# A change to a kernel

A Trainium2 kernel in Tile for eight cores. Each change is traced through the code before it is run; then its result is given, and at the end why.

## The inputs

From the reference program:

~~~python
D_MODEL = 1024
BATCH = 1
SEQ = 1024
DEPTH = 1
D_PLE = 256
CONV_WIDTH = 4
NORM_EPS = 1e-6
RG_WIDTH = D_MODEL // 2
RG_BLOCKS = 8
RG_BLOCK = RG_WIDTH // RG_BLOCKS
RG_C = 8.0
GDN_HEADS = 8
GDN_DK = 128
GDN_DV = 128
GDN_KEY = GDN_HEADS * GDN_DK
GDN_VAL = GDN_HEADS * GDN_DV
GDN_CHUNK = 64
S5_WIDTH = D_MODEL // 2
S5_GROUP = 16
S5_GROUPS = S5_WIDTH // S5_GROUP
S5_STATE = 64
D_MIX = RG_WIDTH + GDN_VAL + S5_WIDTH
N_IN = 2 * RG_WIDTH + 2 * GDN_KEY + 2 * GDN_VAL + 2 * GDN_HEADS + 2 * S5_WIDTH
kernel_name = 'hymba_style_rglru_gdn_s5_hybrid'
_first_inputs = setup_float32
_narrow_inputs = setup_float32
~~~

The reference program's inputs, by name, type and shape, before any split over the cores:

~~~text
x: bfloat16 [1, 1024, 1024]
p: bfloat16 [1, 1, 1024, 256]
norm_g: bfloat16 [1, 1024]
w_in: bfloat16 [1, 1024, 6160]
rg_conv_w: bfloat16 [1, 4, 512]
rg_conv_b: bfloat16 [1, 512]
rg_w_a: bfloat16 [1, 8, 64, 64]
rg_b_a: bfloat16 [1, 512]
rg_w_x: bfloat16 [1, 8, 64, 64]
rg_b_x: bfloat16 [1, 512]
rg_lambda: bfloat16 [1, 512]
gdn_conv_w: bfloat16 [1, 4, 3072]
gdn_a_log: bfloat16 [1, 8]
gdn_dt_bias: bfloat16 [1, 8]
gdn_norm_g: bfloat16 [1, 128]
s5_a_re: bfloat16 [1, 32, 64]
s5_a_im: bfloat16 [1, 32, 64]
s5_b_re: bfloat16 [1, 32, 64, 16]
s5_b_im: bfloat16 [1, 32, 64, 16]
s5_c_re: bfloat16 [1, 32, 16, 64]
s5_c_im: bfloat16 [1, 32, 16, 64]
s5_d: bfloat16 [1, 512]
s5_log_dt: bfloat16 [1, 32]
s5_w_glu: bfloat16 [1, 512, 512]
s5_b_glu: bfloat16 [1, 512]
w_out: bfloat16 [1, 2048, 1024]
ple_norm_g: bfloat16 [1, 1024]
ple_w_gate: bfloat16 [1, 1024, 1024]
ple_w_proj: bfloat16 [1, 256, 1024]
final_norm_g: bfloat16 [1024]
~~~

## The kernel

This version passes the check below. Parts that the changes do not touch are left out, as marked.

~~~python
import numpy as np
import concourse.bass as bass
from concourse import mybir
from concourse.kernels.custom_comms.mesh import tile_mesh_allgather_device, tile_mesh_alltoall_device
F32 = mybir.dt.float32
BF = mybir.dt.bfloat16
FH = mybir.dt.float16
ACT = mybir.ActivationFunctionType
OP = mybir.AluOpType
ALL = [list(range(8))]
CORES = ("core_a", "core_b", "hbm")
EPS = 1e-6
TWO_PI = 6.283185
def input_shard_spec():
    c = CORES
    return {
        "p": (None, None, c, None),
        "rg_conv_w": (None, None, c),
        "rg_conv_b": (None, c),
        "rg_w_a": (None, c, None, None),
        "rg_b_a": (None, c),
        "rg_w_x": (None, c, None, None),
        "rg_b_x": (None, c),
        "rg_lambda": (None, c),
        "gdn_a_log": (None, c),
        "gdn_dt_bias": (None, c),
        "s5_a_re": (None, c, None),
        "s5_a_im": (None, c, None),
        "s5_b_re": (None, c, None, None),
        "s5_b_im": (None, c, None, None),
        "s5_c_re": (None, c, None, None),
        "s5_c_im": (None, c, None, None),
        "s5_d": (None, c),
        "s5_log_dt": (None, c),
    }
def _consts():
    P = np.arange(128)
    loc = P % 64
    j64 = np.arange(64)
    cols = {}
    cols["ident"] = np.eye(128)
    cols["ctab"] = np.repeat(np.arange(128)[None], 128, 0).astype(float)
    cols["jtab"] = np.repeat(np.arange(9)[None], 128, 0).astype(float)
    sel = np.zeros((128, 256))
    for pr in range(2):
        for m in range(128):
            sel[2 * pr + m // 64, pr * 128 + m] = 1
    cols["sel"] = sel
    cols["i2"] = (loc[:, None] == j64[None, :]).astype(float)
    cols["lgt"] = (P[:, None] > P[None, :]).astype(float)
    cols["ucum"] = (P[:, None] <= P[None, :]).astype(float)
    cols["neg"] = np.where(P[:, None] <= P[None, :], 0.0, -30000.0)
    cols["ones"] = np.ones((128, 128))
    lv = []
    for b in (1, 2, 4, 8, 16, 32):
        j, i = loc[:, None], j64[None, :]
        lv.append(((i // (2 * b)) == (j // (2 * b))) & ((i // b) % 2 == 1) & ((j // b) % 2 == 0))
    cols["lev"] = np.concatenate(lv, 1).astype(float)
    E = np.zeros((128, 4, 240))
    for g in range(4):
        for c in range(16):
            E[64 + 16 * g + c, g, 112 + c] = 1
    cols["esel"] = E.reshape(128, -1)
    F = np.zeros((128, 8, 112))
    for t in range(8):
        for c in range(16):
            F[16 * t + c, t, 48 + c] = 0.5
    cols["fsel"] = F.reshape(128, -1)
    off, o, arr = {}, 0, []
    for k, v in cols.items():
        off[k] = (o, v.shape[1])
        o += v.shape[1]
        arr.append(v)
    return np.ascontiguousarray(np.concatenate(arr, 1).astype(np.float16)), off
def kernel(tc, ins, outs):
    nc = tc.nc
    V, S, G, T = nc.vector, nc.scalar, nc.gpsimd, nc.tensor
    pid = nc.partition_id()
    carr, coff = _consts()
    cdram = nc.inline_tensor(carr, name="consts")
    out = outs[0]
    with (
        tc.tile_pool(name="cst", bufs=1) as cst,
        tc.tile_pool(name="wk", bufs=2) as wk,
        tc.psum_pool(name="ps", bufs=4) as pp,
    ):
        _n = [0]
        def sb(shape, dt, name, tag=None):
            return cst.tile(shape, dt, name=name, tag=tag or name)
        def wt(shape, dt, tag, bufs=2):
            _n[0] += 1
            return wk.tile(shape, dt, name=f"{tag}_{_n[0]}", tag=tag, bufs=bufs)
        def ps(shape, tag="pa"):
            _n[0] += 1
            return pp.tile(shape, F32, name=f"ps_{_n[0]}", tag=tag, bufs={"pa": 4, "pb": 2, "pc": 2}[tag])
        with tc.block(schedule_with_timeline_sim=True):
            cc = sb([128, carr.shape[1]], FH, "cc")
            def C(name, a=0, b=None):
                o, w = coff[name]
                return cc[:, o + a : o + (w if b is None else b)]
            def bc(ap, shape):
                return ap.to_broadcast(shape)
            ident = C("ident")
            ones1 = C("ones")[0:1, :]
            x_own = sb([128, 1024], BF, "x_own")
            pA = sb([16, 128], BF, "pA")
            pG = sb([12, 128], BF, "pG")
            pS = sb([16, 128], BF, "pS")
            V.memset(pS[:], 0.0)
            ldt = sb([4, 1], BF, "ldt")
            gdp = sb([128, 2], BF, "gdp")
            bs = sb([128, 2, 2, 16], BF, "bs")
            cs = sb([16, 2, 4, 64], BF, "cs")
            wax = sb([64, 128], BF, "wax")
            gng = sb([128, 128], BF, "gng")
            fgb = sb([128, 1024], BF, "fgb")
            bgl = sb([1, 512], BF, "bgl")
            w_k = sb([128, 8, 130], BF, "w_k")
            wmx = sb([128, 512], BF, "wmx")
            V.memset(wmx[:], 0.0)
            w_sb = sb([128, 8, 512], BF, "w_sb", "w_sb")
            w_u = sb([128, 8, 128], BF, "w_u")
            w_rs = sb([128, 8, 1024], BF, "w_rs")
            w_glu = sb([128, 8, 512], BF, "w_glu")
            w_pj = sb([128, 2, 1024], BF, "w_pj")
            p_sb = sb([128, 256], BF, "p_sb")
            w_in = ins["w_in"][0].rearrange("(k p) n -> p k n", p=128)
            wo = ins["w_out"][0]
            gcw = ins["gdn_conv_w"][0]
            def w_load(eng, tile, dst, src, w):
                eng.dma_start(
                    out=tile[:, :, dst : dst + w], in_=w_in[:, :, bass.ds(pid * w + src, w)],
                    allow_slow_non_contiguous=True,
                )
            SY, AC, PL = nc.sync, nc.scalar, nc.gpsimd
            c0 = 521
            SY.dma_start(out=x_own[:], in_=ins["x"][0][bass.ds(pid * 128, 128), :])
            AC.dma_start(out=cc[:, 0:c0], in_=cdram[:, 0:c0])
            AC.dma_start(out=pA[0:8, :], in_=ins["norm_g"][0].rearrange("(k c) -> k c", c=128))
            AC.dma_start(out=pA[8:16, :], in_=ins["ple_norm_g"][0].rearrange("(k c) -> k c", c=128))
            AC.dma_start(out=ldt[:], in_=ins["s5_log_dt"][0][:, None])
            PL.dma_start(out=pS[0:2, :], in_=ins["s5_a_re"][0].rearrange("(a g) n -> a (g n)", a=2))
            PL.dma_start(out=pS[2:4, :], in_=ins["s5_a_im"][0].rearrange("(a g) n -> a (g n)", a=2))
            PL.dma_start(out=pS[11:12, 0:64], in_=ins["rg_lambda"][:, :])
            PL.dma_start(out=pS[4:8, 0:64], in_=ins["rg_conv_w"][0])
            PL.dma_start(out=pS[8:9, 0:64], in_=ins["rg_conv_b"][:, :])
            PL.dma_start(out=pS[9:10, 0:64], in_=ins["rg_b_a"][:, :])
            PL.dma_start(out=pS[10:11, 0:64], in_=ins["rg_b_x"][:, :])
            PL.dma_start(out=pS[12:16, 0:16], in_=ins["s5_d"][0].rearrange("(g c) -> g c", c=16))
            w_load(SY, w_k, 128, 5120, 1)
            w_load(SY, w_k, 129, 5128, 1)
            w_load(SY, w_k, 0, 2048, 128)
            for part in range(3):
                SY.dma_start(out=pG[4 * part : 4 * part + 4, :], in_=gcw[:, bass.ds(pid * 128 + part * 1024, 128)])
            w_load(SY, w_u, 64, 5136, 64)
            w_load(SY, w_u, 0, 0, 64)
            for i, nm in enumerate(("re", "im")):
                SY.dma_start(out=bs[:, i], in_=ins["s5_b_" + nm][0].rearrange("(a g) n c -> (g n) a c", a=2))
                SY.dma_start(out=cs[:, i], in_=ins["s5_c_" + nm][0].rearrange("g c n -> c g n"))
            SY.dma_start(out=gdp[:, 0:1], in_=ins["gdn_a_log"][0].partition_broadcast(128))
            SY.dma_start(out=gdp[:, 1:2], in_=ins["gdn_dt_bias"][0].partition_broadcast(128))
            SY.dma_start(out=cc[:, c0:], in_=cdram[:, c0:])
            SY.dma_start(out=wax[:, 0:64], in_=ins["rg_w_a"][0, 0])
            SY.dma_start(out=wax[:, 64:128], in_=ins["rg_w_x"][0, 0])
            SY.dma_start(out=gng[:], in_=ins["gdn_norm_g"][0].partition_broadcast(128))
            SY.dma_start(out=bgl[:], in_=ins["s5_b_glu"][:, :])
            expm = sb([128, 8], F32, "expm")
            V.memset(expm[:], -0.5)
            eulr = sb([128, 2], F32, "eulr")
            V.memset(eulr[:], float(np.e))
            def rsqrt(out_ap, in_ap, mul, eps, tag):
                w = in_ap.shape[1]
                t_ = wt([128, w], F32, tag)
                G.tensor_scalar(out=t_[:], in0=in_ap, scalar1=float(mul), scalar2=float(eps), op0=OP.mult, op1=OP.add)
                G.tensor_tensor(out=out_ap, in0=t_[:], in1=expm[:, 0:w], op=OP.pow)
            ssx = sb([128, 2], F32, "ssx")
            junk = sb([128, 1024], BF, "junk", "kt")
            V.scalar_tensor_tensor(out=junk[:], in0=x_own[:], scalar=1.0, in1=x_own[:], op0=OP.mult, op1=OP.mult, accum_out=ssx[:, 0:1])
            epst = sb([128, 1], F32, "epst")
            V.memset(epst[:], EPS)
            S.activation(out=ssx[:, 1:2], in_=ssx[:, 0:1], func=ACT.Sqrt, scale=1.0 / 1024, bias=epst[:])
            V.reciprocal(out=ssx[:, 1:2], in_=ssx[:, 1:2])
            dgx = sb([128, 128], BF, "dgx")
            V.tensor_scalar(out=dgx[:], in0=ident, scalar1=ssx[:, 1:2], scalar2=None, op0=OP.mult)
            pcA = sb([128, 16], F32, "pcA")
            pt = ps([128, 16])
            T.matmul(pt[:], pA[:], C("ident", 0, 16)[0:16, :], start=True, stop=True)
            V.tensor_copy(pcA[:], pt[:])
            hno = [sb([128, 4, 128], BF, f"hno{i}") for i in range(2)]
            hn = [sb([128, 8, 4, 128], BF, f"hn{i}") for i in range(2)]
            for hh in range(2):
                pt = ps([128, 4, 128])
                for k in range(4):
                    kk = hh * 4 + k
                    T.matmul(pt[:, k, :], x_own[:, kk * 128 : kk * 128 + 128], dgx[:], start=True, stop=True)
                V.tensor_tensor(out=hno[hh][:], in0=pt[:], in1=bc(pcA[:, hh * 4 : hh * 4 + 4][:, :, None], [128, 4, 128]), op=OP.mult)
                tile_mesh_allgather_device(
                    tc, hn[hh][:].rearrange("p r k t -> p r (k t)"), hno[hh][:].rearrange("p k t -> p (k t)"),
                    "R p f -> S p R f", replica_groups=ALL, stream=f"hn{hh}",
                )
            pw = ps([128, 512], "pb")
            for _ in range(4):
                T.matmul(pw[:], wmx[:, 0:128], wmx[:], start=True, stop=True)
            for _ in range(11):
                T.matmul(pw[:], hno[1][:, 0, :], hno[1][:].rearrange("p a b -> p (a b)"), start=True, stop=True)
            def gate(dst, src):
                V.tensor_copy(dst, src)
            gate(w_sb[0:1, 0, 0:512:64], hno[1][0:1, 0, 0:8])
            for dst, src, w in ((256, 512, 64), (320, 5648, 64), (128, 3072, 128), (0, 1024, 128), (384, 4096, 128)):
                w_load(SY, w_sb, dst, src, w)
            gate(p_sb[0:1, 0:1], hno[1][0:1, 0, 0:1])
            gate(w_pj[0:1, 0, 0:1], hno[1][0:1, 0, 0:1])
            gate(w_glu[64:65, 0, 0:1], hno[1][64:65, 0, 0:1])
            gate(w_rs[0:1, 0, 0:1], hno[1][0:1, 0, 0:1])
            gate(w_rs[64:65, 0, 0:1], hno[1][64:65, 0, 0:1])
            gate(fgb[0:1, 0:1], hno[1][0:1, 0, 0:1])
            SY.dma_start(out=p_sb[:], in_=ins["p"][0, 0])
            SY.dma_start(out=w_pj[:], in_=ins["ple_w_proj"][0].rearrange("(k p) n -> p k n", p=128))
            SY.dma_start(out=w_glu[64:128], in_=ins["s5_w_glu"][0].rearrange("(k p) n -> p k n", p=64))
            SY.dma_start(out=w_rs[0:64], in_=wo[0:512].rearrange("(k p) n -> p k n", p=64))
            SY.dma_start(out=w_rs[64:128], in_=wo[1536:2048].rearrange("(k p) n -> p k n", p=64))
            SY.dma_start(out=fgb[:], in_=ins["final_norm_g"][:].partition_broadcast(128))
            pcG = sb([128, 12], F32, "pcG")
            pt = ps([128, 12])
            T.matmul(pt[:], pG[:], C("ident", 0, 12)[0:12, :], start=True, stop=True)
            V.tensor_copy(pcG[:], pt[:])
            dconv = sb([128, 12, 128], BF, "dconv")
            for i in (4, 5, 6, 7, 0, 1, 2, 3, 8, 9, 10, 11):
                V.tensor_scalar(out=dconv[:, i, :], in0=ident, scalar1=pcG[:, i : i + 1], scalar2=0.5, op0=OP.mult, op1=OP.mult)
            pcS = sb([128, 16], F32, "pcS")
            pt = ps([128, 16], "pc")
            T.matmul(pt[:], pS[:], C("ident", 0, 16)[0:16, :], start=True, stop=True)
            V.tensor_copy(pcS[:], pt[:])
            lg = sb([128, 2], F32, "lg")
            pt = ps([128, 2], "pc")
            for pr in range(2):
                T.matmul(pt[:, pr : pr + 1], C("sel", pr * 128, pr * 128 + 128)[0:4, :], ldt[:], start=True, stop=True)
            dt_ = sb([128, 2], F32, "dt_")
            V.tensor_copy(lg[:], pt[:])
            G.tensor_tensor(out=dt_[:], in0=eulr[:], in1=lg[:], op=OP.pow)
            nea = sb([128, 1], F32, "nea")
            gdf = sb([128, 2], F32, "gdf")
            V.tensor_copy(gdf[:], gdp[:])
            G.tensor_tensor(out=nea[:], in0=eulr[:, 0:1], in1=gdf[:, 0:1], op=OP.pow)
            qkvT = sb([128, 3, 1027], BF, "qkvT")
            uT = sb([128, 1027], BF, "uT")
            V.memset(qkvT[:, :, 0:3], 0.0)
            V.memset(uT[:, 0:3], 0.0)
            sg2 = sb([128, 1024], BF, "sg2")
            zsb = sb([128, 8, 128], BF, "zsb")
            ab = sb([128, 8, 2], F32, "ab")
            def proj(w, c, hf, tag):
                pt = ps([128, 512], tag)
                for k in range(8):
                    T.matmul(pt[:], w[:, k, c : c + 128], hn[k // 4][:, hf * 4 : hf * 4 + 4, k % 4, :], start=(k == 0), stop=(k == 7))
                return pt
            def proj_z(t):
                pt = ps([128, 4, 128], "pb")
                for tt in range(4):
                    for k in range(8):
                        T.matmul(pt[:, tt, :], hn[k // 4][:, t + tt, k % 4, :], w_sb[:, k, 384:512], start=(k == 0), stop=(k == 7))
                S.copy(zsb[:, t : t + 4, :], pt[:])
            def proj_qkv(w, c, ct, hf, tag):
                pt = proj(w, c, hf, tag)
                dst = qkvT[:, ct, 3 + hf * 512 : 515 + hf * 512]
                if hf == 0:
                    V.tensor_copy(dst, pt[:])
                else:
                    S.copy(dst, pt[:])
            kps = [ps([128, 512]) for _ in range(2)]
            abp = ps([128, 8, 2])
            for hf in range(2):
                for k in range(4):
                    T.matmul(kps[hf][:], w_k[:, k, 0:128], hn[0][:, hf * 4 : hf * 4 + 4, k, :], start=(k == 0), stop=False)
            pw = ps([128, 512], "pb")
# ... lines 276 to 311 left out
            DT = sb([128, 8, 128], FH, "DT")
# ... lines 313 to 325 left out
            r5 = sb([128, 5, 8], F32, "r5")
            def conv(part, hf, tag="pa"):
                pt = ps([128, 4, 128], tag)
                for tt in range(4):
                    t = hf * 4 + tt
                    for j in range(4):
                        T.matmul(pt[:, tt, :], qkvT[:, part, t * 128 + j : t * 128 + j + 128], dconv[:, part * 4 + j, :], start=(j == 0), stop=(j == 3))
                th = wt([128, 4, 128], BF, "thc")
                S.activation(out=th[:], in_=pt[:], func=ACT.Tanh)
                V.scalar_tensor_tensor(out=sil[:, part, hf * 4 : hf * 4 + 4, :], in0=th[:], scalar=1.0, in1=pt[:], op0=OP.add, op1=OP.mult)
            def scale(eng, dst, part, t, col):
                if eng is S:
                    return S.activation(out=dst, in_=sil[:, part, t, :], func=ACT.Copy, scale=col[:, t : t + 1])
                eng.tensor_scalar(out=dst, in0=sil[:, part, t, :], scalar1=col[:, t : t + 1], scalar2=None, op0=OP.mult)
            def transp(i, src, hf, tag="pa"):
                pt = ps([128, 4, 128], tag)
                for tt in range(4):
                    T.matmul(pt[:, tt, :], src[:, hf * 4 + tt, :], ident, start=True, stop=True)
                dst = tT[:, i, hf * 512 : hf * 512 + 512].rearrange("p (a b) -> p a b", a=4)
                S.copy(dst, pt[:])
            NT = sb([128, 8, 128], FH, "NT")
            AqT = sb([128, 8, 128], FH, "AqT")
            TT = sb([128, 8, 64], FH, "TT")
            TM = sb([128, 8, 64], FH, "TM")
            XP = sb([128, 8, 64], FH, "XP")
            XQ = sb([128, 8, 64], FH, "XQ")
            TF = sb([128, 8, 128], FH, "TF")
# ... lines 353 to 360 left out
            for hf in range(2):
                tl = range(hf * 4, hf * 4 + 4)
                hs = slice(hf * 4, hf * 4 + 4)
                for t in tl:
                    j1 = wt([128, 128], BF, "jk")
                    if t % 2:
                        V.scalar_tensor_tensor(out=j1[:], in0=sil[:, 1, t, :], scalar=1.0, in1=sil[:, 1, t, :], op0=OP.mult, op1=OP.mult, accum_out=ssq[:, 1, t : t + 1])
                    else:
                        S.activation(out=j1[:], in_=sil[:, 1, t, :], func=ACT.Square, accum_out=ssq[:, 1, t : t + 1])
                rsqrt(rr[:, 1, hs], ssq[:, 1, hs], 1.0, EPS, "rs4")
# ... lines 371 to 402 left out
            for l in range(1, 6):
                for hf in range(2):
# ... lines 405 to 420 left out
                    if l < 5:
                        V.tensor_copy(TT[:, hs], p2[:])
                    else:
                        for r in halves:
                            V.tensor_copy(TF[r, hs, r], p2[r])
# ... lines 426 to 445 left out
            MAG = 12582912.0
            def frac(dst, src, shape, tag, bufs=2):
                r = wt(shape, F32, tag, bufs)
                V.tensor_scalar(out=r[:], in0=src, scalar1=MAG, scalar2=None, op0=OP.add)
                V.tensor_scalar(out=r[:], in0=r[:], scalar1=MAG, scalar2=None, op0=OP.subtract)
                V.tensor_tensor(out=dst, in0=src, in1=r[:], op=OP.subtract)
# ... lines 452 to 540 left out
            BT = sb([128, 4, 128], BF, "BT")
# ... lines 542 to 559 left out
            for s in range(8):
                nc.sync.dma_start(out=toep[16 * (7 - s) : 16 * (7 - s) + 16, :, 16 * s : 128], in_=krow[:, :, 0 : 128 - 16 * s])
            rgp = sb([64, 8], F32, "rgp")
            V.tensor_scalar(out=rgp[:, 4:5], in0=spx[0:64, 2, 8:9], scalar1=-4.0, scalar2=None, op0=OP.mult)
            V.tensor_scalar(out=rgp[:, 5:6], in0=spx[0:64, 2, 8:9], scalar1=4.0, scalar2=None, op0=OP.mult)
            V.tensor_scalar(out=rgp[:, 6:8], in0=pcS[0:64, 9:11], scalar1=0.5, scalar2=None, op0=OP.mult)
            for hf in range(2):
                pt = proj(w_u, 0, hf, "pb")
                (V.tensor_copy if hf == 0 else S.copy)(uT[:, 3 + hf * 512 : 515 + hf * 512], pt[:])
            for hf in range(2):
                pt = proj(w_sb, 256, hf, "pb")
# ... lines 571 to 612 left out
            U = sb([128, 4, 128], BF, "U")
# ... lines 614 to 642 left out
            t7 = sb([128, 2, 128], F32, "t7")
            t8 = sb([128, 2, 128], F32, "t8")
            V.tensor_tensor(out=t7[:], in0=wsc[:, 0], in1=cosT, op=OP.mult)
            G.tensor_tensor(out=t5[:], in0=wsc[:, 1], in1=sinT, op=OP.mult)
            V.tensor_tensor(out=xs[:, 0, :, 1:129], in0=t7[:], in1=t5[:], op=OP.subtract)
            V.tensor_tensor(out=t8[:], in0=wsc[:, 0], in1=sinT, op=OP.mult)
            G.tensor_tensor(out=t6[:], in0=wsc[:, 1], in1=cosT, op=OP.mult)
            V.tensor_tensor(out=xs[:, 1, :, 1:129], in0=t8[:], in1=t6[:], op=OP.add)
            yp = ps([128, 4, 128], "pc")
            for g in range(4):
                pr, r0 = g // 2, (g % 2) * 64
                T.matmul(yp[:, g, :], toep[:, g, :], U[:, g, :], start=True, stop=False)
                T.matmul(yp[:, g, :], clr[:, g, 1:9, :], xs[:, 0, pr, 0:128], start=False, stop=False)
                T.matmul(yp[:, g, :], ncli[:, g, 1:9, :], xs[:, 1, pr, 0:128], start=False, stop=True)
            ysb = rgB[:, 0:512].rearrange("p (a b) -> p a b", a=4)
            y3 = rgB[:, 512:1024].rearrange("p (a b) -> p a b", a=4)
            z5 = sb([128, 4, 128], BF, "z5")
            S.copy(ysb[:], yp[:])
            V.tensor_tensor(out=y3[:], in0=ysb[:], in1=ysb[:], op=OP.mult)
            V.tensor_scalar(out=y3[:], in0=y3[:], scalar1=0.044715, scalar2=1.0, op0=OP.mult, op1=OP.add)
            V.tensor_tensor(out=y3[:], in0=y3[:], in1=ysb[:], op=OP.mult)
            S.activation(out=y3[:], in_=y3[:], func=ACT.Tanh, scale=float(np.sqrt(2 / np.pi)))
            V.scalar_tensor_tensor(out=z5[:], in0=y3[:], scalar=1.0, in1=ysb[:], op0=OP.add, op1=OP.mult)
            for hh in range(2):
                pt = ps([128, 4, 128], "pc")
                for tq in range(4):
                    t = hh * 4 + tq
                    for g in range(4):
                        o = t * 112 + 48 - 16 * g
                        T.matmul(pt[64:128, tq, :], C("fsel", o, o + 64), z5[:, g, :], start=(g == 0), stop=(g == 3))
                dst = sRS[64:128, :, 0:128].rearrange("p s (c t) -> p t s c", t=8)[:, hh * 4 : hh * 4 + 4]
                S.copy(dst, pt[64:128].rearrange("p t (s c) -> p t s c", s=8))
            V.scalar_tensor_tensor(out=sRS[64:128, :, 128:256], in0=sRS[64:128, :, 0:128], scalar=0.25, in1=sg2[64:128].rearrange("p (s t) -> p s t", s=8), op0=OP.mult, op1=OP.mult)
            rRS = sb([128, 8, 256], BF, "rRS", "qkvT")
            tile_mesh_alltoall_device(tc, rRS[:], sRS[:], replica_groups=ALL, stream="rs")
            for hf in range(2):
                proj_qkv(w_sb, 128, 2, hf, "pb")
            for hf in range(2):
                proj_qkv(w_sb, 0, 0, hf, "pb")
            for hf in range(2):
                conv(2, hf, "pb")
                for t in range(hf * 4, hf * 4 + 4):
                    scale(V, wuin[:, t, 0:128], 1, t, r5[:, 3])
                    scale(S, wuin[:, t, 128:256], 2, t, sqb)
                    scale(S, kdec[:, t, :], 1, t, r5[:, 4])
            for hf in range(2):
                conv(0, hf, "pb")
            for hf in range(2):
                hs = slice(hf * 4, hf * 4 + 4)
                for t in range(hf * 4, hf * 4 + 4):
                    j1 = wt([128, 128], BF, "jq")
                    S.activation(out=j1[:], in_=sil[:, 0, t, :], func=ACT.Square, accum_out=ssq[:, 0, t : t + 1])
                rsqrt(rr[:, 0, hs], ssq[:, 0, hs], 1.0, EPS, "rs4")
                G.tensor_scalar(out=r5[:, 0, hs], in0=rr[:, 0, hs], scalar1=float(128 ** -0.5), scalar2=None, op0=OP.mult)
                G.tensor_tensor(out=r5[:, 1, hs], in0=r5[:, 0, hs], in1=eg[:, hs], op=OP.mult)
            for hf in range(2):
                hs = slice(hf * 4, hf * 4 + 4)
                for t in range(hf * 4, hf * 4 + 4):
                    scale(V, qn[:, t, :], 0, t, r5[:, 0])
                    scale(S, qe[:, t, :], 0, t, r5[:, 1])
                transp(1, qn, hf, "pb")
                pt = ps([128, 4, 128], "pb")
                for tt in range(4):
                    t = hf * 4 + tt
                    sl = slice(t * 128, t * 128 + 128)
                    T.matmul(pt[:, tt, :], tT[:, 0, sl], tT[:, 1, sl], start=True, stop=True)
                V.tensor_tensor(out=AqT[:, hs], in0=pt[:], in1=DT[:, hs], op=OP.mult)
            for t in (0, 4):
                proj_z(t)
            gz = sb([128, 8, 128], BF, "gz")
            S.activation(out=gz[:], in_=zsb[:], func=ACT.Tanh, scale=0.5)
            V.scalar_tensor_tensor(out=gz[:], in0=gz[:], scalar=1.0, in1=zsb[:], op0=OP.add, op1=OP.mult)
            G.tensor_tensor(out=gz[:], in0=gz[:], in1=bc(gng[:][:, None, :], [128, 8, 128]), op=OP.mult)
            nW = sb([128, 8, 128], FH, "nW")
            Ub = sb([128, 8, 128], BF, "Ub")
            PT = sb([128, 8, 128], FH, "PT")
            QT = sb([128, 8, 128], FH, "QT")
            for t in range(0, 8, 2):
                pt = ps([128, 2, 256])
                for tt in range(2):
                    T.matmul(pt[:, tt, :], TF[:, t + tt, :], wuin[:, t + tt, :], start=True, stop=True)
                S.mul(nW[:, t : t + 2, :], pt[:, :, 0:128], -1.0)
                V.tensor_copy(Ub[:, t : t + 2, :], pt[:, :, 128:256])
            for t in range(7):
                pt = ps([128, 128])
                T.matmul(pt[:], nW[:, t, :], kdec[:, t, :], start=True, stop=True)
                V.scalar_tensor_tensor(out=PT[:, t, :], in0=ident, scalar=egl[:, t : t + 1], in1=pt[:], op0=OP.mult, op1=OP.add)
            for hf in range(2):
                pt = ps([128, 4, 128])
                for tt in range(4):
                    t = hf * 4 + tt
                    T.matmul(pt[:, tt, :], qe[:, t, :], ident, start=True, stop=False)
                    T.matmul(pt[:, tt, :], nW[:, t, :], AqT[:, t, :], start=False, stop=True)
                S.copy(QT[:, hf * 4 : hf * 4 + 4, :], pt[:])
            w_g0 = sb([128, 5, 1024], BF, "w_g0", "nt")
            w_g1 = sb([128, 3, 1024], BF, "w_g1", "sil")
            SY.dma_start(out=w_g0[:], in_=wo[512:1152].rearrange("(k p) n -> p k n", p=128))
            SY.dma_start(out=w_g1[:], in_=wo[1152:1536].rearrange("(k p) n -> p k n", p=128))
            w_gt0 = sb([128, 4, 1024], BF, "w_gt0", "hn0")
            w_gt1 = sb([128, 4, 1024], BF, "w_gt1", "hn1")
            SY.dma_start(out=w_gt0[:], in_=ins["ple_w_gate"][0, 0:512].rearrange("(k p) n -> p k n", p=128))
            SY.dma_start(out=w_gt1[:], in_=ins["ple_w_gate"][0, 512:1024].rearrange("(k p) n -> p k n", p=128))
            sG = sb([128, 8, 128], BF, "sG")
            sso = sb([128, 8], F32, "sso")
            ro = sb([128, 8], F32, "ro")
            sts = [None]
            for t in range(7):
                sps = ps([128, 128])
                T.matmul(sps[:], kdec[:, t, :], Ub[:, t, :], start=True, stop=(t == 0))
                if t:
                    T.matmul(sps[:], PT[:, t, :], sts[t][:], start=False, stop=True)
                sn = wt([128, 128], BF, "st", 8)
                V.tensor_copy(sn[:], sps[:])
                sts.append(sn)
            for hf in range(2):
                hs = slice(hf * 4, hf * 4 + 4)
                op_ = ps([128, 4, 128])
                for tt in range(4):
                    t = hf * 4 + tt
                    T.matmul(op_[:, tt, :], AqT[:, t, :], Ub[:, t, :], start=True, stop=(t == 0))
                    if t:
                        T.matmul(op_[:, tt, :], QT[:, t, :], sts[t][:], start=False, stop=True)
                for tt in range(4):
                    t = hf * 4 + tt
                    j1 = wt([128, 128], BF, "jo")
                    S.activation(out=j1[:], in_=op_[:, tt, :], func=ACT.Square, accum_out=sso[:, t : t + 1])
                yo = wt([128, 4, 128], BF, "yo", 2)
                V.tensor_tensor(out=yo[:], in0=op_[:], in1=gz[:, hs, :], op=OP.mult)
                rsqrt(ro[:, hs], sso[:, hs], 4.0 / 128, 4 * EPS, "rso")
                pt = ps([128, 4, 128])
                for tt in range(4):
                    t = hf * 4 + tt
                    dgo = wt([128, 128], BF, "dgo", 4)
                    V.tensor_scalar(out=dgo[:], in0=ident, scalar1=ro[:, t : t + 1], scalar2=None, op0=OP.mult)
                    T.matmul(pt[:, tt, :], yo[:, tt, :], dgo[:], start=True, stop=True)
                S.copy(sG[:, hs, :], pt[:])
            rG = sb([128, 8, 128], BF, "rG", "zsb")
            tile_mesh_alltoall_device(tc, rG[:], sG[:], replica_groups=ALL, stream="g")
            gls = []
            for hh in range(2):
                pt = ps([128, 4, 128], "pc")
                for b in range(4):
                    rb = hh * 4 + b
                    T.matmul(pt[64:128, b, :], bgl[:, rb * 64 : rb * 64 + 64], ones1, start=True, stop=False)
                    for k in range(8):
                        T.matmul(pt[64:128, b, :], w_glu[64:128, k, rb * 64 : rb * 64 + 64], rRS[64:128, k, 0:128], start=False, stop=(k == 7))
                gls.append(pt)
            for hh in range(2):
                th = wt([128, 4, 128], BF, "th5")
                S.activation(out=th[64:128], in_=gls[hh][64:128], func=ACT.Tanh, scale=0.5)
                V.scalar_tensor_tensor(out=rRS[64:128, hh * 4 : hh * 4 + 4, 0:128], in0=th[64:128], scalar=1.0, in1=rRS[64:128, hh * 4 : hh * 4 + 4, 128:256], op0=OP.add, op1=OP.mult)
            h1 = sb([128, 1024], F32, "h1", "wuin")[:]
            tlt = sb([128, 3, 1024], F32, "tlt", "rg3")
            h2, th2 = tlt[:, 0, :], tlt[:, 1, :]
            hb = sb([128, 1024], BF, "hb", "qe")
            st2 = sb([128, 8], F32, "st2")
            hps = [ps([128, 512], "pb") for _ in range(2)]
            for src, wf, first in ((rRS, lambda k: w_rs[:, k], True), (rG, lambda k: w_g0[:, k] if k < 5 else w_g1[:, k - 5], False)):
                for hh in range(2):
                    for k in range(8):
                        T.matmul(hps[hh][:], src[:, k, 0:128], wf(k)[:, hh * 512 : hh * 512 + 512], start=(first and k == 0), stop=(not first and k == 7))
            hT = sb([128, 8, 128], BF, "hT", "qn")
            for hh in range(2):
                sl = slice(hh * 512, hh * 512 + 512)
                V.tensor_tensor(out=h1[:, sl], in0=hps[hh][:], in1=x_own[:, sl], op=OP.add)
                S.copy(hb[:, sl], h1[:, sl])
                pt = ps([128, 4, 128])
                for k in range(4):
                    kk = hh * 4 + k
                    T.matmul(pt[:, k, :], hb[:, kk * 128 : kk * 128 + 128], ident, start=True, stop=True)
                if hh == 0:
                    V.tensor_tensor(out=hT[:, 0:4], in0=pt[:], in1=bc(pcA[:, 8:12][:, :, None], [128, 4, 128]), op=OP.mult)
                else:
                    V.tensor_tensor(out=hT[:, 4:8], in0=pt[:], in1=bc(pcA[:, 12:16][:, :, None], [128, 4, 128]), op=OP.mult)
            for hh in range(2):
                sl = slice(hh * 512, hh * 512 + 512)
                jk = wt([128, 512], BF, "thg")
                S.activation(out=jk[:], in_=h1[:, sl], func=ACT.Square, accum_out=st2[:, hh : hh + 1])
            V.tensor_tensor(out=st2[:, 2:3], in0=st2[:, 0:1], in1=st2[:, 1:2], op=OP.add)
            rsqrt(st2[:, 3:4], st2[:, 2:3], 4.0 / 1024, 4 * EPS, "rsh")
            gps = [ps([128, 512]) for _ in range(2)]
            for hh in range(2):
                for k in range(8):
                    T.matmul(gps[hh][:], hT[:, k, :], (w_gt0, w_gt1)[k // 4][:, k % 4, hh * 512 : hh * 512 + 512], start=(k == 0), stop=(k == 7))
            for hh in range(2):
                sl = slice(hh * 512, hh * 512 + 512)
                th = th2[:, sl]
                S.activation(out=th, in_=gps[hh][:], func=ACT.Tanh, scale=st2[:, 3:4])
                V.scalar_tensor_tensor(out=th, in0=th, scalar=1.0, in1=pj[:, sl], op0=OP.add, op1=OP.mult)
                V.tensor_tensor(out=h2[:, sl], in0=th, in1=h1[:, sl], op=OP.add)
                jk = wt([128, 512], BF, "thg")
                S.activation(out=jk[:], in_=h2[:, sl], func=ACT.Square, accum_out=st2[:, 4 + hh : 5 + hh])
            V.tensor_tensor(out=st2[:, 6:7], in0=st2[:, 4:5], in1=st2[:, 5:6], op=OP.add)
            rsqrt(st2[:, 7:8], st2[:, 6:7], 1.0 / 1024, EPS, "rsh")
            for hh in range(2):
                sl = slice(hh * 512, hh * 512 + 512)
                V.tensor_tensor(out=h2[:, sl], in0=h2[:, sl], in1=fgb[:, sl], op=OP.mult)
            ob = sb([128, 1024], BF, "ob", "kt")
            V.tensor_scalar(out=ob[:, 0:512], in0=h2[:, 0:512], scalar1=st2[:, 7:8], scalar2=None, op0=OP.mult)
            S.activation(out=ob[:, 512:1024], in_=h2[:, 512:1024], func=ACT.Copy, scale=st2[:, 7:8])
            every = sb([128, 8, 1024], BF, "every", "w_rs")
            tile_mesh_allgather_device(tc, every[:], ob[:], "R p f -> S p R f", replica_groups=ALL)
            nc.sync.dma_start(out=out[0].rearrange("(r p) f -> p r f", p=128), in_=every[:])
~~~

## The check

Each version is built for the chip and then run in the instruction-level simulator with its race detector on. The run must end, and the outputs must be finite and agree with the reference within bounds. A version can fail by a data race, a semaphore race, a deadlock, NaN or inf, wrong values, a read of memory that it has not written, or a refusal by the build. The simulator fills memory that was never written with NaN and refuses most reads of bytes that still belong to an earlier tile. Tile gives a tile its slot at its first write; tiles of one tag take their slots in the order in which the code first writes them, while other ready work may be reordered; a deadlock over slots is found when the kernel is built.

## Change 1, to the kernel above

~~~diff
--- before.py
+++ after.py
@@ -1,6 +1,7 @@
 import numpy as np
 import concourse.bass as bass
 from concourse import mybir
+from concourse.libnrt import PhysicalAddress, get_dma_mask_from_physical, physical_to_logical_core_id
 from concourse.kernels.custom_comms.mesh import tile_mesh_allgather_device, tile_mesh_alltoall_device
 F32 = mybir.dt.float32
 BF = mybir.dt.bfloat16
@@ -72,6 +73,8 @@
         o += v.shape[1]
         arr.append(v)
     return np.ascontiguousarray(np.concatenate(arr, 1).astype(np.float16)), off
+def _phys_table(node):
+    return {physical_to_logical_core_id(k, node): k for k in range(128)}
 def kernel(tc, ins, outs):
     nc = tc.nc
     V, S, G, T = nc.vector, nc.scalar, nc.gpsimd, nc.tensor
@@ -840,6 +843,22 @@
             ob = sb([128, 1024], BF, "ob", "kt")
             V.tensor_scalar(out=ob[:, 0:512], in0=h2[:, 0:512], scalar1=st2[:, 7:8], scalar2=None, op0=OP.mult)
             S.activation(out=ob[:, 512:1024], in_=h2[:, 512:1024], func=ACT.Copy, scale=st2[:, 7:8])
-            every = sb([128, 8, 1024], BF, "every", "w_rs")
-            tile_mesh_allgather_device(tc, every[:], ob[:], "R p f -> S p R f", replica_groups=ALL)
-            nc.sync.dma_start(out=out[0].rearrange("(r p) f -> p r f", p=128), in_=every[:])
+        every = sb([128, 8, 1024], BF, "every", "w_rs")
+        with tc.collective(replica_groups=ALL, shared_outs=[every[:]], sems=1, stream="o") as c2:
+            (recv,) = c2.sems
+            for arm in tc.SwitchCoreId([mybir.EngineType.Pool]):
+                rank = arm.logical % 8
+                phys = _phys_table(arm.node_id_4)
+                peers = [phys[arm.logical - rank + r] for r in range(8)]
+                if rank:
+                    root = PhysicalAddress.from_phys(peers[0], node_id=arm.node_id_4)
+                    c2.remote_dma(
+                        every[:, rank, :], ob[:], remote_sem=recv, pid=root.pnc, routing_id=root.rid,
+                        dma_engine_mask=get_dma_mask_from_physical(arm.pa.phys, peers[0]),
+                    )
+                else:
+                    c2.wait_entry_barrier(synchronizes=[every[:]])
+                    got = sum(bin(get_dma_mask_from_physical(q, arm.pa.phys)).count("1") for q in peers[1:])
+                    c2.wait_inc(recv, got, acquire=[every[:]])
+        nc.sync.dma_start(out=out[0][0:128, :], in_=ob[:])
+        nc.sync.dma_start(out=out[0][128:1024, :].rearrange("(r p) f -> p r f", p=128), in_=every[:, 1:8, :])
~~~

### Trace

1. The hunks, in order.
 - A new import brings in `PhysicalAddress`, `get_dma_mask_from_physical` and `physical_to_logical_core_id`.
 - `_phys_table(node)` is a build-time dict from logical to physical core over 128 ids.
 - The tail loses the eight-way `tile_mesh_allgather_device` into `every` and the full store from `every`. `every` keeps `[128, 8, 1024]` BF and tag `w_rs`, but moves out of the `tc.block`.
 - A collective with stream "o" and one semaphore `recv` is added. A Pool-only `SwitchCoreId` has non-root arms send `ob` and the root arm wait.
 - Two stores on `nc.sync` follow: rows 0 to 127 from `ob`, and rows 128 to 1023 from `every[:, 1:8, :]`.

2. Does the new tile fit its slot? `w_rs` is `[128, 8, 1024]` BF, 8 x 1024 x 2 = 16384 bytes per partition. `every` has the same shape and dtype, and `cst` has `bufs=1` for the tag. Space does not grow, so this closes.

3. Is `w_rs` finished with before `every` takes the slot? The last readers of `w_rs` are the `hps` matmuls, `wf(k)` being `w_rs[:, k]` for src `rRS`. `h1`, `hT`, `gps`, `h2` and `ob` all descend from them. On one core the data chain orders those reads before `ob`. A peer's write into the root needs more, because the root may be behind the peer. The root arm has `c2.wait_entry_barrier(synchronizes=[every[:]])`, and the collective names `shared_outs=[every[:]]`, which is the declaration that the root's slot must be ready. How `remote_dma` waits on the sender's side is not printed, so no fault rests on it.

4. The arms by hand, within one group of eight.
 - Logical 0 gives `rank = 0`, so `peers` is the physical ids of logical 0 to 7, and the `else` branch runs.
 - Logical 3 gives `rank = 3`, `arm.logical - rank = 0`, the same `peers`, and a send of `ob` to `every[:, 3, :]` on `peers[0]`.
 - Logical 7 sends to `every[:, 7, :]`.
 Each sender's destination is `[128, 1024]`, as is `ob`. The destinations are disjoint slabs 1 to 7 of 2048 bytes per partition, so no two senders overlap. Slab 0 has no writer.

5. Does the root read slab 0? Its rows come from `out=out[0][0:128, :], in_=ob[:]`, and the second store takes `every[:, 1:8, :]`. Row `(r p)` with r = 0 takes slab 1 and goes to rows 128 to 255. The last trip, r = 6, takes slab 7 to rows 896 to 1023. For the root the layout is correct and the two output ranges are disjoint.

6. Does the root's wait count match the increments? `got` adds the set bits of `get_dma_mask_from_physical(q, peers[0])` for q in `peers[1:]`. Each sender passes the mask for `(arm.pa.phys, peers[0])`, which is the same pair of arguments in the same order. If each engine in the mask posts one increment, the sum is exactly the total from all seven. The Trainium skill's DMA page says each participating engine's last descriptor is a strongly ordered +1 that lands after that engine's data, and that only the full total means everything landed. The wait is for the full total, so a partial fill cannot pass it. The exact posting rule of `remote_dma` is not printed; nothing visible contradicts the sum.

7. Is the root's store ordered behind that wait? `c2.wait_inc(recv, got, acquire=[every[:]])` ties `every` to the Pool wait, and the SP store reads `every`. Tile has the dependency through the acquired tile, so the root's order closes.

8. The same tail on a non-root core, logical 3. Its arm contains only `c2.remote_dma(every[:, rank, :], ob[:], ...)`. The `pid` and `routing_id` are those of `peers[0]`, so the bytes land in the root's SBUF, not core 3's. No peer names core 3 as destination: every sender's `root` is `peers[0]`. So nothing writes `every` on core 3 under that name.

9. Is the second store confined to the root? The line `nc.sync.dma_start(out=out[0][128:1024, :]..., in_=every[:, 1:8, :])` stands after the `with`, at kernel level and outside the `for arm` loop. All eight cores issue it. On core 3 it reads 7 x 2048 = 14336 bytes per partition from the `w_rs` slot. Before the change `tile_mesh_allgather_device(tc, every[:], ob[:], ...)` wrote all eight slabs on every core; removing it removes that writer.

10. What does the slot hold on core 3? The last earlier writers are `SY.dma_start(out=w_rs[0:64], ...)` and `SY.dma_start(out=w_rs[64:128], ...)`, which fill it with `w_out` rows for the earlier tile. No later write on core 3 replaces them. Could `shared_outs` count as a write? It can make Tile treat the tile as produced and give it a slot, so the build need not object, but it puts no bytes there. The check refuses most reads of bytes that still belong to an earlier tile.

11. Could the non-root contents not matter? Rows 0 to 127 on core 3 are also core 3's own rows, not rank 0's, since `ob` is computed from `x_own` at `pid * 128`. Only rank 0's output can then be right. Whether the comparison takes one core's output is not printed. Even if it does, the read in step 9 still happens on seven cores and comes before any comparison.

12. Remaining operands. `ob` is SBUF BF, the stores are plain same-dtype DMAs on SP, and their last dim is contiguous. The two output ranges do not overlap. These close.

13. Weighing. Root layout, increment sum and slot size hold as printed. The unguarded store of `every[:, 1:8, :]` on the seven non-root cores has no local or remote writer on any schedule, so a refused read is the fault expected first. NaN or wrong non-root outputs rank behind it. The remaining chance of passing lies in the simulator treating the shared tile as written and the comparison taking only the root.

Verdict before the run: it reads memory that it has not written, or goes out of bounds (chance of passing: 23 in 100).

### Result

The version read memory that it had not written, or went out of bounds.

~~~text
concourse.bass_interp.WorkerFailure: Worker process crashed during simulation: 2 (exit code 1), 3 (exit code 1), 4 (exit code 1), 5 (exit code 1), 6 (exit code 1), 7 (exit code 1), 8 (exit code 1)
Worker 2 raised RuntimeError: Attempt to read data for sbuf tensor every_1957 (id: 217) accessed memory that's potentially conflicting with
- w_rs_130 (line 92, id: 23)
(The other workers' errors are in this exception's `raised`, and on stderr.)
~~~

## Trying a fix

Step 9 found this fault: worker 2, like workers 3 to 8, reads `every_1957`, whose bytes still belong to `w_rs_130`, through the `nc.sync` store of `every[:, 1:8, :]` after the arms. Only the root receives those slabs, so the store belongs in the root's arm, on its one engine, Pool.

~~~diff
--- before.py
+++ after.py
@@ -861,4 +861,4 @@
                     got = sum(bin(get_dma_mask_from_physical(q, arm.pa.phys)).count("1") for q in peers[1:])
                     c2.wait_inc(recv, got, acquire=[every[:]])
+                    nc.gpsimd.dma_start(out=out[0][128:1024, :].rearrange("(r p) f -> p r f", p=128), in_=every[:, 1:8, :])
         nc.sync.dma_start(out=out[0][0:128, :], in_=ob[:])
-        nc.sync.dma_start(out=out[0][128:1024, :].rearrange("(r p) f -> p r f", p=128), in_=every[:, 1:8, :])
~~~

No non-root core reads `every` any more. On the root the store reads the acquired tile inside the arm, so it waits for that arm's `got`, and slabs 1 to 7 reach rows 128 to 1023. The slot and the sum do not change. Two risks remain: the build may object to a plain Pool DMA inside the collective's arm, and rows 128 to 1023 stay unwritten on seven cores, which fails if the comparison takes their outputs too. Chance of passing: 66 in 100.

The patched version passed the check.

The pass confirms that the store was at fault and that Pool can issue it in the root's arm; it was not run on a chip. That workers 3 to 8 make the same read follows from the code; the message gives worker 2's read, and of 3 to 8 only that they crashed. The patch cures the fault and gives up the SP queue for that store. A second `SwitchCoreId` after the collective might hold the store instead; that was not tried.

## Why change 1 failed

The deciding rule comes from the check: most reads of bytes that still belong to an earlier tile are refused, this store's read among them, and declaring `every` in `shared_outs` puts no bytes in it. Before the change the allgather filled the buffer on each core ahead of the store.

On a chip the printed code would make seven cores store leftover weight rows into their `out`; not run. Whether anyone reads those copies is not printed, but since the patched version leaves those rows unwritten and passes, harm beyond useless stores is unclear.

The trace in hindsight. Steps 8 to 10 decided it, and the slab arithmetic, 14336 bytes, checks.

Step 7 is loose: "ties `every` to the Pool wait" is false, since by default `wait_inc` executes nothing; later accesses of `every` on this core wait for the count. Its conclusion holds.

Step 11's doubt is settled in part: in the patched version the seven other cores leave rows 128 to 1023 unwritten and still put their own `ob` in rows 0 to 127, so the check does not need a full output from them. Step 13's "NaN" alternative did not occur; the message names the earlier tile.

Steps 3 and 6 left open unprinted rules for `remote_dma`; the patched version keeps those lines, and its pass bears them out for the simulator only.

To carry over. When an all-core gather becomes a send to one root, check that each later read of the receive buffer runs only on the root, or that something writes the bytes read on the other cores too. Otherwise those cores read an earlier tile's bytes, or bytes that were never written.
